# A change to a kernel

A Trainium2 kernel in raw Bass. Each change is traced through the code before it is run; then its result is given, and at the end why.

## The inputs

From the reference program:

~~~python
D_MODEL = 1024
BATCH = 1
SEQ = 512
DEPTH = 2
CTX_LEN = 256
GRID_W = 64
N_MIXERS = 4
MLP_HIDDEN = 4 * D_MODEL
N_MOD = 6
NORM_EPS = 1e-6
NEG_INF = -1e30
ATTN_HEADS = 16
ATTN_KV_HEADS = 4
ATTN_GROUP = ATTN_HEADS // ATTN_KV_HEADS
HEAD_DIM = D_MODEL // ATTN_HEADS
WINDOW = 128
ATTN_BLOCK = 128
ROPE_BASE = 10000.0
ROPE_AXIS_DIM = HEAD_DIM // 2
ROPE_FREQS = ROPE_AXIS_DIM // 2
GLA_HEADS = 4
GLA_KEY_DIM = D_MODEL // 2
GLA_VAL_DIM = D_MODEL
GLA_DK = GLA_KEY_DIM // GLA_HEADS
GLA_DV = GLA_VAL_DIM // GLA_HEADS
GLA_GATE_RANK = 16
GLA_TAU = 16.0
SCAN_CHUNK = 64
RWKV_HEAD_SIZE = 64
RWKV_HEADS = D_MODEL // RWKV_HEAD_SIZE
RWKV_DECAY_RANK = 64
RWKV_AAA_RANK = 64
RWKV_GATE_RANK = 128
RWKV_LN_EPS = 64e-5
L2_EPS = 1e-12
HGRN_EXPAND = 128
HGRN_HEADS = D_MODEL // HGRN_EXPAND
HGRN_FORGET_DIM = HGRN_HEADS * HGRN_EXPAND
HGRN_IN_DIM = D_MODEL // HGRN_HEADS
N_ATTN_LAYERS = (DEPTH + 3) // N_MIXERS
N_GLA_LAYERS = (DEPTH + 2) // N_MIXERS
DEPTH_2 = 1
CHUNK = 64
def setup_inputs(seed=0):
    out = dict(first_inputs(seed))
    for name, value in second_inputs(seed + 1).items():
        if name != "x":
            out[name + "_2"] = value
    return out
def setup_inputs(seed=0):
    import zlib
    import numpy as np
    out = dict(_drawn_inputs(seed))
    spreads = {}
    factors = {'g_post_mix': 3.098,
     'g_pre_mlp': 3.933,
     'g_post_mlp': 3.417,
     'attn_sink': 8.0,
     'gla_g_norm': 5.267,
     'mix_norm_gain_2': 5.508,
     'b_gate_2': 8.0,
     'q_gain_2': 8.0,
     'k_gain_2': 8.0,
     'rel_bias_2': 7.785,
     'ssm_lambda_re_2': 188.592,
     'ssm_lambda_im_2': 10.226,
     'ssm_log_step_2': 3.302,
     'ssm_b_re_2': 23.326,
     'ssm_b_im_2': 21.641,
     'ssm_c_re_2': 23.464,
     'ssm_c_im_2': 23.508,
     'b_glu_2': 36.629,
     'group_bias_2': 64.0,
     'expert_bias_2': 64.0,
     'ffn_norm_gain_2': 8.0}
    for name, (base, spread) in spreads.items():
        noise = np.random.default_rng([zlib.crc32(name.encode()), seed]).standard_normal(out[name].shape)
        drawn = base * np.exp(spread * noise) if base else spread * noise
        out[name] = jnp.asarray(drawn.astype(out[name].dtype))
    for name, factor in factors.items():
        out[name] = (out[name] * factor).astype(out[name].dtype)
    return out
~~~

## The kernel

This version passes the check below. Parts that the changes do not touch are left out, as marked.

~~~python
from contextlib import ExitStack
import concourse.bass as bass
import numpy as np
from concourse import mybir
F32 = mybir.dt.float32
FR = mybir.dt.float32r
I32 = mybir.dt.int32
ALU = mybir.AluOpType
ACT = mybir.ActivationFunctionType
AX = mybir.AxisListType
P = 128
D = 1024
KT = D // P
LAT, CTX = 512, 256
# ... lines 15 to 23 left out
RING, WRING, BANKS = 4, 2, 4
# ... lines 25 to 28 left out
CELLS = 7
ERING = 8
ROUTE_STEPS = (12, 16, 25, 39, 58, 60)
# ... lines 32 to 51 left out
    def dense(name, col, which=0, row=0):
# ... lines 53 to 87 left out
        dense("gla_w_o", t * P)
    for i in range(MLP_STEPS):
        for t in range(KT):
            dense("w_mlp_in", (8 * i + t) * P, 1)
        for t in range(KT):
            dense("w_mlp_out", t * P, 1, i * D)
    for t in range(4):
        dense("w_in_2", 1536 + t * P)
    for half in range(2):
        for t in (2 * half, 2 * half + 1):
            dense("w_in_2", t * P)
            dense("w_in_2", 512 + t * P)
        for t in (2 * half, 2 * half + 1):
            dense("w_in_2", 1024 + t * P)
    for t in range(16):
        dense("w_in_2", 2048 + t * P)
    for t in range(2):
        dense("w_glu_2", 2 * t * P)
    for t in range(KT):
        dense("w_branch_2", t * P)
    for t in range(KT):
        dense("w_out_2", t * P)
    for g in range(EXPERT_GROUPS):
        for e in range(EXPERTS_PER):
            for name in ("w_e_gate_2", "w_e_up_2"):
                for t in range(2):
                    dense(name, t * P, EXPERTS_PER * g + e)
        for t in range(KT):
            dense("w_e_down_2", t * P, 0, g * D)
    return tiles
class At:
    def __init__(self, kinds):
        self.kinds = kinds
        self.u = self.d = self.n = 0
        self.it = None
        self.per = (0, 0, 0)
    def enter(self, it, u, d, n):
        self.it, self.per = it, (u, d, n)
    def leave(self, trips):
        self.u += (trips - 1) * self.per[0]
        self.d += (trips - 1) * self.per[1]
        self.n += (trips - 1) * self.per[2]
        self.it, self.per = None, (0, 0, 0)
    def next_dense(self):
        self.u += 1
        self.d += 1
        self.to_dense()
    def to_dense(self):
        while self.u < len(self.kinds) and not self.kinds[self.u]:
            self.u += 1
    def _times(self, static, per, mod):
        if self.it is None or per == 0:
            return static
        assert per % mod == 0
        return self.it * (per // mod) + static
    def tile(self, add=1):
        return self._times(self.u // RING + add, self.per[0], RING)
    def landed(self):
        if self.it is None:
            return 16 * (self.u // RING + 1)
        return self.it * (16 * (self.per[0] // RING)) + 16 * (self.u // RING + 1)
    def dense(self, add):
        return self._times(self.d + add, self.per[1], 1)
    def group(self, add=1):
        return self._times(self.n + add, self.per[2], 1)
    def bank_uses(self):
        return self._times(self.n // BANKS, self.per[2], BANKS)
def parts_of(tokens):
    return [(0, LAT, 0), (LAT, T, 1)] if tokens == T else [(0, LAT, 0)]
def halves_of(tokens):
    return [(0, LAT, 0), (LAT, T, 1)] if tokens == T else [(0, 256, 0), (256, 512, 0)]
def cuts_of(tokens):
    return [(0, 384), (384, 768)] if tokens == T else [(0, 512)]
def backbone_kernel(nc, a, out_d):
    ctx = ExitStack()
    kinds = [t[0] for t in schedule()]
    NRING = len(kinds) - EXPERT_GROUPS * GROUP_TILES
    RING_USES = [len(range(i, NRING, RING)) for i in range(RING)]
    DENSE_SPLITS = sum(kinds[:NRING])
    QUADS = []
# ... lines 168 to 173 stand in the diff
            if name not in sem_cache:
                sem_cache[name] = ctx.enter_context(nc.semaphore(name))
            return sem_cache[name]
        def sb(stack, name, shape, dt=F32):
            return stack.enter_context(nc.sbuf_tensor(name, shape, dt))
        X = sb(ctx, "X", [P, KT, T])
        with ExitStack() as s0:
            PT = sb(s0, "PT", [P, PT_RING, 512])
            QB = sb(s0, "QB", [P, 2, 4, P], FR)
            SPREAD = sb(s0, "SPREAD", [P, 4, P])
            RC = sb(s0, "RC", [P, 2, 2, P])
            RCT = sb(s0, "RCT", [64, 512])
            RCS = sb(s0, "RCS", [64, 16])
            OU = sb(s0, "OU", [P, 2, 2, P])
        with ExitStack() as s7:
            PAIRS = sb(s7, "PAIRS", [P, KT, T])
        with ExitStack() as s9:
            G = sb(s9, "G", [P, 2, CELLS, KT, P], FR)
            MW0 = sb(s9, "MW0", [P, 2, 4, TILE], FR)
            HT = sb(s9, "HT", [P, 2, KT, P], FR)
        HH = sb(ctx, "HH", [P, KT, T], FR)
        HL = sb(ctx, "HL", [P, KT, T], FR)
        with ExitStack() as s8:
            A2F = sb(s8, "A2F", [P, 2, KT, T])
        A2 = sb(ctx, "A2", [P, 2, KT, T], FR)
        AH, AL = A2[:, 0, :, :], A2[:, 1, :, :]
        with ExitStack() as s11:
            MRAW = sb(s11, "MRAW", [P, ERING, TILE])
        RAW = sb(ctx, "RAW", [P, RING, TILE])
        WH = sb(ctx, "WH", [P, WRING, TILE], FR)
        WL = sb(ctx, "WL", [P, WRING, TILE], FR)
        TQ = sb(ctx, "TQ", [P, 2, T])
        TR = sb(ctx, "TR", [P, T])
        VECS = sb(ctx, "VECS", [P, NVEC])
        ROWS = sb(ctx, "ROWS", [P, NROW])
        CONST = sb(ctx, "CONST", [P, 4 * P])
        MOD = sb(ctx, "MOD", [P, 96, 2])
        MODT = sb(ctx, "MODT", [P, 20, 2])
        AMP = sb(ctx, "AMP", [P, 4, KT, 2])
        GATE = sb(ctx, "GATE", [P, 4, KT, 2])
        EPSV = sb(ctx, "EPSV", [P, 1])
        QUARTER = sb(ctx, "QUARTER", [P, 2])
        SSMP = sb(ctx, "SSMP", [P, 13, 16])
        NIL = sb(ctx, "NIL", [P, 1])
        IDENT, ONES, SWAP, HALVES = (CONST[:, i * P:(i + 1) * P] for i in range(4))
        def s6_small():
            return (3 * KT * 20 + 14 * 16 + 64 + 8 + 8 + P + 16 + 16 + 24 + 32 + 8 + 8 + 8 + 40 + 40 + 32 + 80 + 24)
        def vec(name, i=0, n=1):
            at = VEC[name][0] + i
            return VECS[:, at:at + n]
        with ExitStack() as s1:
            KDH = sb(s1, "KDH", [P, KV_HEADS, T], FR)
            KDL = sb(s1, "KDL", [P, KV_HEADS, T], FR)
            VF = sb(s1, "VF", [P, T // P, KV_HEADS, 2 * HD])
            COND = sb(s1, "COND", [P, 2, D])
            MPROD = sb(s1, "MPROD", [P, D])
            COS = sb(s1, "COS", [P, LAT])
            SIN = sb(s1, "SIN", [P, LAT])
            BAND = sb(s1, "BAND", [P, 3 * P])
            BANDF = sb(s1, "BANDF", [P, 2, P], FR)
            IDF = sb(s1, "IDF", [P, P], FR)
            TOP = sb(s1, "TOP", [P, 2, GROUP])
            SHIFT = sb(s1, "SHIFT", [P, 2, GROUP], FR)
            SINKS = sb(s1, "SINKS", [P, GROUP, GROUP])
            PICK = sb(s1, "PICK", [P, P], FR)
            DELTA = sb(s1, "DELTA", [P, 2, GROUP, GROUP])
            NEGSINK = sb(s1, "NEGSINK", [P, KV_HEADS, GROUP])
            SINKD = sb(s1, "SINKD", [P, KV_HEADS, GROUP, GROUP])
            COLS = sb(s1, "COLS", [P, 2])
        with ExitStack() as s3:
            QT = sb(s3, "QT", [P, LAT])
            KEYS = sb(s3, "KEYS", [P, 2, T])
            VT = sb(s3, "VT", [P, T // P, GLA_DV])
            B = sb(s3, "B", [P, 2, T])
            BC = sb(s3, "BC", [P, T])
            QD = sb(s3, "QD", [P, 2, LAT])
            KI = sb(s3, "KI", [P, 2, LAT])
            KEF = sb(s3, "KEF", [P, 2, T])
            KE = sb(s3, "KE", [P, T // P, P])
            O = sb(s3, "O", [P, 2, LAT])
# ... lines 254 to 277 left out
        with ExitStack() as s6:
# ... lines 279 to 294 left out
            GSLOT = sb(s6, "GSLOT", [P, CELLS, 5])
            WEIGHT = sb(s6, "WEIGHT", [P, CELLS, 4])
            LOGIT = sb(s6, "LOGIT", [P, 4, 20])
            GATES5 = sb(s6, "GATES5", [P, 4, 5])
            SEL = sb(s6, "SEL", [P, 4, CELLS * P], FR)
            MW1 = sb(s6, "MW1", [P, 2, 4, TILE], FR)
        with ExitStack() as s12:
            BEFORE = sb(s12, "BEFORE", [P, s6_small()])
            SELT = sb(s12, "SELT", [P, CELLS, LAT], FR)
# ... lines 304 to 318 left out
        def UT(t):
            return X[:, 2 * t:2 * t + 2, LAT:T]
        def quarters(x):
            return x.rearrange("p (a n) -> p a n", n=256)
        def QUERIES(h):
            return X[:, 6:8, LAT:T] if h % 2 else quarters(QT[:, :])
        def VALUES(h, m):
            return X[:, m, LAT:T] if h % 2 else VT[:, m, :]
# ... lines 327 to 378 left out
        def gla_bank(*name):
            return DP[:, GLA_AT[name] % BANKS, :]
        def gla_made(e, *name):
            e.wait_ge(mm_done, GLA_AT[name] + 1)
        def gla_free(*name):
            return bank_free[GLA_AT[name] % BANKS]
        def gla_read(e, *name):
            e.wait_ge(gla_free(*name), GLA_AT[name] // BANKS + 1)
# ... lines 387 to 400 left out
        LOGITS = X[0:40, 0:2, LAT:T]
        DP = ctx.enter_context(nc.psum_tensor("DP", [P, BANKS, 512], F32))
        XP = ctx.enter_context(nc.psum_tensor("XP", [P, 4, 512], F32))
# ... lines 404 to 410 left out
        bank_free = [sem(f"bank_read{i}") for i in range(BANKS)]
# ... lines 412 to 433 left out
        ROUTE_LOGITS, ROUTE_GROUP, ROUTE_CELLS, ROUTE_EXPERT, ROUTE_GATES, ROUTE_SLOTS = ROUTE_STEPS
        GATHER_GROUPS = 32
        expert_landed = raw_full + [sem(f"expert_landed{i}") for i in range(RING, ERING)]
        def bank(at):
            return at.n % BANKS
        def wait_group(e, at):
            e.wait_ge(mm_done, at.group())
        def wait_read(e, at, back=0):
            e.wait_ge(bank_free[(at.n - back) % BANKS], at._times((at.n - back) // BANKS + 1, at.per[2], BANKS))
        def split_high(act, at, nxt):
# ... lines 444 to 446 left out
            if at is not None and at.n:
# ... lines 448 to 474 left out
        def group_begin(pe, at):
            if at.n >= BANKS:
                pe.wait_ge(bank_free[at.n % BANKS], at.bank_uses())
        def tile_begin(pe, at):
            pe.wait_ge(raw_done[at.u % RING], at.tile())
        def feature_group(pe, at, xh, xl, cut, ready=None, ks=range(KT), wk=0):
            w = at.d % WRING
            group_begin(pe, at)
            for i, k in enumerate(ks):
                if ready is not None:
# ... lines 485 to 496 left out
        def feature_tiles_by_k(pe, at, xh, xl, cuts, ready, tiles=1, also=None):
# ... lines 498 to 506 left out
            for k in range(KT):
                ready(pe, k)
                if also is not None:
# ... lines 510 to 530 left out
        def first_tiles(pe, at, nm, tokens, plan=((0, 0), (1, 0), (0, 1), (1, 1)), also=None):
# ... lines 532 to 540 left out
            for half, (a0, b0, s) in enumerate(halves_of(tokens)):
                for k in range(KT):
                    norm_wait(pe, nm, "low", KT * half + k + 1)
                    if also is not None:
# ... lines 545 to 552 left out
        def token_tiles(pe, at, tiles, n=1, xh=HH, xl=HL, first_done=None):
# ... lines 554 to 558 left out
            for m in range(tiles):
# ... lines 560 to 566 left out
                if m == 0 and first_done is not None:
# ... lines 568 to 669 left out
        def out_square(act, nm, tokens, k, half=None):
            a0, b0 = (0, tokens) if half is None else halves_of(tokens)[half][0:2]
# ... lines 672 to 674 left out
        def out_add(dve, nm, tokens, k, half=None):
            a0, b0 = (0, tokens) if half is None else halves_of(tokens)[half][0:2]
            n = k if half is None else KT - 2 + 2 * half + k - (KT - 2)
# ... lines 678 to 695 left out
        def out_terms(dve, nm, tokens, am, half, between=None):
            a0, b0, s = halves_of(tokens)[half]
            norm_wait(dve, nm, "rstd", 2 * half + 2)
            for k in range(KT + 1):
# ... lines 700 to 702 left out
                if k >= 1:
                    norm_wait(dve, nm, "term", KT * half + k)
                    dve.tensor_tensor(X[:, k - 1, a0:b0], X[:, k - 1, a0:b0], Y[:, k - 1, a0:b0], ALU.add
                                      ).then_inc(sem("norm_x"), 1)
                if between is not None:
                    between(k)
        def in_square(act, out, nm, tokens, half, k):
# ... lines 710 to 713 left out
            act.activation(TQ[:, k % 2, a0:b0], X[:, k, a0:b0], ACT.Square).then_inc(sem("norm_squared"), 1)
# ... lines 715 to 720 left out
        def in_scale(dve, nm, tokens, am, sh, half):
# ... lines 722 to 727 left out
            for k in range(KT):
                if k >= 2:
                    norm_wait(dve, nm, "low", KT * half + k - 1)
                dve.scalar_tensor_tensor(TQ[:, k % 2, a0:b0], X[:, k, a0:b0], am(k, s), TR[:, a0:b0], ALU.mult, ALU.mult
# ... lines 732 to 752 left out
        def after(name, per=1, base=0):
            return lambda e, k: e.wait_ge(sem(name), base + per * (k + 1))
        def Xk(tokens):
            return lambda k: X[:, k, 0:tokens]
# ... lines 757 to 776 left out
        def _(sp):
# ... lines 778 to 783 left out
            for k in range(KT):
                sp.dma_start(X[:, k, :], a["x"][:, k, :]).then_inc(sem(f"x_landed{k // 4}"), 16)
# ... lines 786 to 794 left out
            sp.wait_ge(sem("route"), ROUTE_CELLS)
            group_of = [sp.value_load(GROUP_OF[0:1, c:c + 1], min_val=0, max_val=EXPERT_GROUPS - 1) for c in range(CELLS)]
            for i in range(RING):
                sp.wait_ge(raw_done[i], RING_USES[i])
            for i, (c, kind) in enumerate(QUADS):
# ... lines 800 to 807 left out
            for k in range(KT):
                sp.wait_ge(sem("quad_read"), len(QUADS) + k + 1)
                sp.dma_start(out_d[:, k, :], X[:, k, 0:LAT]).then_inc(sem("stored"), 16)
            sp.wait_ge(sem("stored"), 16 * KT)
        @block.gpsimd
        def _(pool):
# ... lines 814 to 840 left out
            for c in range(CELLS):
                pool.tensor_scalar(SELT[:, c, :], DROW, SLOT[:, c:c + 1], None, ALU.is_equal).then_inc(sem("slots_picked"), 1)
        @block.tensor
        def _(pe):
# ... lines 845 to 928 left out
            for b in range(BANKS):
# ... lines 930 to 1023 left out
            def first_outputs(k):
                pe.wait_ge(sem("gla_low"), k + 1)
                for t in range(2):
                    last = three(pe, DP[:, (GLA_FIRST + len(GLA_AT) + t) % BANKS, :], WH[:, t, k * P:(k + 1) * P], WL[:, t, k * P:(k + 1) * P],
# ... lines 1028 to 1197 left out
            for b in range(BANKS):
# ... lines 1199 to 1260 left out
            def router_product(k):
# ... lines 1262 to 1265 left out
                if k == 0:
                    pe.matmul(XP[0:20, 0, :], RWHL[:, k, 0, :], AL[:, k, 0:LAT], start=False, stop=False)
                if k == KT - 1:
                    last.then_inc(sem("router_made"), 1)
            def token_turns(k):
                for h in range(2):
                    group_begin(pe, at)
                    for m in range(4):
                        last = pe.transpose(DP[:, bank(at), m * P:(m + 1) * P], (AH, AL)[h][:, k, m * P:(m + 1) * P].bitcast(F32), IDENT)
                    last.then_inc(mm_done, 1)
                    at.n += 1
            for t in range(KT):
                if t == 0:
                    feature_tiles_by_k(pe, at, HH, HL, c512, after("merged_low"))
                else:
                    feature_tile(pe, at, HH, HL, c512)
                if t >= 1:
                    if t == 1:
                        pe.wait_ge(sem("router_split"), 2)
                    router_product(t - 1)
            assert at.n == DENSE_GROUPS
            token_turns(0)
            router_product(KT - 1)
            norm_wait(pe, "ffn", "added", KT - 1)
            for m in range(4):
                last = pe.matmul(XP[:, 2, m:m + 1], TR[:, m * P:(m + 1) * P], ONES[:, 0:1], start=True, stop=True)
            last.then_inc(sem("norm_summed"), 1)
            pe.wait_ge(sem("router_split"), 3)
            for m in range(4):
                last = pe.transpose(XP[:, 0, m * 40:(m + 1) * 40], LOGITS[:, m // 2, m % 2 * P:m % 2 * P + P], IDENT[0:40, 0:40])
            last.then_inc(sem("router_made"), 1)
            token_turns(1)
            token_turns(2)
            pe.wait_ge(sem("route"), ROUTE_GROUP)
            pe.matmul(XP[:, 1, 0:16], TRI[:, :], RT[:, 3, 0:16], start=True, stop=True)
            pe.matmul(XP[:, 1, 16:32], ONES, RT[:, 3, 0:16], start=True, stop=True).then_inc(sem("router_made"), 1)
            for k in range(3, KT):
                token_turns(k)
            def slot_weights():
                pe.wait_ge(sem("tokens_selected"), 12)
                pe.matmul(XP[:, 2, :].rearrange("p (m n) -> p m n", n=P), ONES, DIAG, start=True, stop=True).then_inc(sem("router_made"), 1)
                pe.wait_ge(sem("route"), ROUTE_GATES)
                for c in range(CELLS):
                    for m in range(4):
                        last = pe.matmul(XP[:, 3, 10 * c:10 * c + 10], SEL[:, m, c * P:(c + 1) * P],
                                         GATE10[:, m, :, :].rearrange("p h e -> p (h e)"), start=(m == 0), stop=(m == 3))
                last.then_inc(sem("router_made"), 1)
            for b in range(BANKS):
                wait_read(pe, at, b + 1)
            pe.wait_ge(sem("tokens_selected"), 8)
            for o, k in enumerate(GATHER_ORDER):
                if o == 5:
                    slot_weights()
                for h in range(2):
                    for a0, b0 in ((0, LAT), (LAT, CELLS * P)):
                        group_begin(pe, at)
                        for m in range(4):
                            last = pe.matmul(DP[:, bank(at), 0:b0 - a0], HTOK(k, h)[:, m * P:(m + 1) * P], SEL[:, m, a0:b0],
                                             start=(m == 0), stop=(m == 3))
                        last.then_inc(mm_done, 1)
                        at.n += 1
            for b in range(BANKS):
                wait_read(pe, at, b + 1)
            def quad(i, c, kind):
                pe.wait_ge(sem("expert_taken"), 4 * i + 4)
                if i >= BANKS:
                    pe.wait_ge(sem("quad_read"), i - BANKS + 1)
                if kind >= 4:
                    pe.wait_ge(sem("turned_low"), 2 * c + 2)
                out = DP[:, i % BANKS, :].rearrange("p (a n) -> p a n", n=P)
                for k in range(KT):
                    xh, xl = (G[:, h, c, k, :] if kind < 4 else HT[:, h, k, :] for h in range(2))
                    wh, wl = (MW(i, h)[:, :, k * P:(k + 1) * P] for h in range(2))
                    last = three(pe, out, xh, xl, wh, wl, k == 0, k == KT - 1)
                last.then_inc(sem("quad_made"), 1)
            def turn(c):
                pe.wait_ge(sem("hidden_made"), 4 * c + 4)
                if c:
                    pe.wait_ge(sem("turned_low"), 2 * c)
                for f in range(KT):
# ... lines 1346 to 1355 stand in the diff
            pe.wait_ge(sem("quad_read"), len(QUADS))
# ... lines 1357 to 1365 stand in the diff
        def _(act):
            at, nxt = At(kinds), At(kinds)
            nxt.to_dense()
            act.wait_ge(loads, 16 * NLOADS)
            act.wait_ge(sem("cond_landed"), 16)
            for s in range(2):
                act.activation(SIG[:, s, :], COND[:, s, :], ACT.Sigmoid).then_inc(cond_done, 1)
            act.wait_ge(cond_done, 5)
            for s in range(2):
                act.activation(COND_TURNED[:, :, s], DPF[:, s * D:(s + 1) * D:P], ACT.Copy).then_inc(cond_done, 1)
            def mod_copied(j, t):
                act.wait_ge(sem("mod_turned"), j + 1)
                act.sem_inc(raw_done[t % RING], 1)
                if j >= 2:
                    act.wait_ge(sem("mod_product"), j - 1)
                for half in range(2):
                    act.activation(WT(j)[:, 512 * half:512 * half + 512], DP[:, 2 * (j % 2) + half, :], ACT.Copy).then_inc(sem("mod_copied"), 1)
            def mod_kept(j, t):
                act.wait_ge(sem("mod_product"), j + 1)
                act.activation(MODT[:, t, :], XP[:, 2 + j % 2, 0:2], ACT.Copy).then_inc(sem("mods_kept"), 1)
            for k in range(KT):
                if k < len(TURNED_MODS):
                    mod_copied(k, TURNED_MODS[k])
                act.wait_ge(sem(f"x_landed{k // 4}"), 64)
                norm_square(act, "pre0", Xk(T), T, k)
                if 0 < k <= len(TURNED_MODS):
                    mod_kept(k - 1, TURNED_MODS[k - 1])
            split_high(act, None, nxt)
            split_high(act, None, nxt)
            act.wait_ge(sem("eps_set"), 2)
            norm_rstd(act, "pre0", T)
            act.dma_start(COS[:, :], a["rope"][:, 0:LAT]).then_inc(rope_loads, 16)
            act.dma_start(SIN[:, :], a["rope"][:, LAT:2 * LAT]).then_inc(rope_loads, 16)
            act.dma_start(BAND[:, :], a["rope"][:, 2 * LAT:]).then_inc(rope_loads, 16)
            norm_high(act, "pre0", T, shift(0, 0))
            at.u = 16
            def copy_group(out, scale=1.0):
                wait_group(act, at)
                act.activation(out, DP[:, bank(at), 0:384] if out.shape[-1] == 384 else DP[:, bank(at), 0:out.shape[-1]],
                               ACT.Copy, scale=scale).then_inc(bank_free[bank(at)], 1)
                at.n += 1
            def copy_feature(r, scale):
                if r >= 2:
                    act.wait_ge(sem("rope_low"), rope_splits(r - 2))
                for c in range(2):
                    copy_group(TQ[:, r % 2, 384 * c:384 * c + 384], scale)
                at.u += 1
                at.d += 1
            def rope_high(r):
                act.wait_ge(sem("rope_done"), r + 1)
                if r >= 2:
                    for e in range(2):
                        act.activation(A2[64 * e:64 * e + 64, e, r - 2, :], TQ[64 * e:64 * e + 64, r % 2, :], ACT.Copy
                                       ).then_inc(sem("rope_high"), 1)
                else:
                    for e in range(2):
                        for half in range(2):
                            act.activation(KDH[64 * half:64 * half + 64, 2 * r + e, :], TQ[64 * e:64 * e + 64, r % 2, :],
                                           ACT.Copy).then_inc(sem("rope_high"), 1)
            act.wait_ge(rope_loads, 48)
            act.activation(IDF[:, :], IDENT, ACT.Copy).then_inc(sem("band_ready"), 1)
            act.activation(BANDF[:, :, :], BAND[:, :].rearrange("p (b n) -> p b n", n=P)[:, 0:3:2, :], ACT.Copy
                           ).then_inc(sem("band_ready"), 1)
            act.wait_ge(sem("sink_steps"), 2)
            for g in range(KV_HEADS):
                act.activation(KDL[64:P, g, :], ONES[64:P, 0:1].to_broadcast((64, T)), ACT.Copy, scale=COLS[64:P, 0:1]
                               ).then_inc(sem("band_ready"), 1)
            split_high_behind(act, at, nxt, 2)
            copy_feature(0, 1.0)
            split_high_behind(act, at, nxt, 2)
            copy_feature(1, 1.0)
            for r in range(2, 10):
                rope_high(r - 2)
                if r > 2:
                    split_high(act, at, nxt)
                copy_feature(r, QUERY)
            split_high(act, at, nxt)
            rope_high(8)
            for m in range(T // P):
                wait_group(act, at)
# ... lines 1446 to 1891 left out
            for t in range(KT):
# ... lines 1893 to 1897 left out
                act.activation(AH[:, t, 0:LAT], X[:, t, 0:LAT], ACT.Copy, scale=vec("ffn_gain", t)).then_inc(sem("norm_high"), 1)
                norm_square(act, "ffn", Xk(LAT), LAT, t)
                at.n, at.u, at.d = at.n + 1, at.u + 1, at.d + 1
            act.wait_ge(sem("router_made"), 1)
# ... lines 1902 to 1910 left out
                    act.wait_ge(sem("route"), ROUTE_LOGITS)
# ... lines 1912 to 1918 left out
            for o, k in enumerate(GATHER_ORDER):
                if o == 2:
                    act.wait_ge(sem("route"), ROUTE_EXPERT)
                    act.activation(RT[:, 6, 0:16], RT[:, 6, 0:16], ACT.Exp).then_inc(sem("route_exp"), 1)
                    act.preload_act_table(ACT.Silu)
                for h in range(2):
                    for a0, b0 in ((0, 4), (4, CELLS)):
                        wait_group(act, at)
                        act.activation(G[:, h, a0:b0, k, :], DP[:, bank(at), 0:P * (b0 - a0)].rearrange("p (c n) -> p c n", n=P),
# ... lines 1928 to 1930 left out
                if o == 5:
                    act.wait_ge(sem("router_made"), 4)
                    act.activation(DROW, XP[:, 2, :], ACT.Copy).then_inc(sem("route_exp"), 1)
            def quad_left(i, c, kind):
                act.wait_ge(sem("quad_made"), i + 1)
                if kind < 4:
# ... lines 1937 to 1939 left out
                    if n == 0:
                        act.wait_ge(sem("route"), ROUTE_SLOTS)
                    act.activation(SILU(n), DP[:, i % BANKS, 0:256], ACT.Silu, scale=GSLOT[:, c, 4:5]).then_inc(sem("expert_silu"), 1)
                else:
                    at_k = 4 * (kind - 4)
                    act.activation(G[:, 0, c, at_k:at_k + 4, :].rearrange("p k n -> p (k n)"), DP[:, i % BANKS, :], ACT.Copy
# ... lines 1946 to 1951 left out
            for i, (c, kind) in enumerate(QUADS):
                if i:
                    quad_left(i - 1, *QUADS[i - 1])
                if kind == 1 and c:
                    turned_high(c - 1)
                if kind == 4 and c == CELLS - 1:
                    turned_high(c)
                if 2 <= i + 1 < len(QUADS):
# ... lines 1960 to 1963 left out
        def _(dve):
# ... lines 1965 to 1967 left out
            def sink_constants():
# ... lines 1969 to 1972 left out
                dve.tensor_reduce(COLS[:, 0:1], IDENT[:, 64:68], AX.X, ALU.max).then_inc(sem("sink_steps"), 1)
# ... lines 1974 to 2059 left out
            def maxima(n, g, b, near):
                w, q = P * (len(near) + 2), n % 2
                for c in range(GROUP):
                    i = 4 * n + c
                    dve.wait_ge(sem("scored"), i + 1)
                    dve.tensor_reduce(TOP[:, q, c:c + 1], DPF[:, i % 2 * 1024 + 768 - w:i % 2 * 1024 + 768], AX.X, ALU.max
# ... lines 2066 to 2129 left out
            def boundary(out, nm, tokens, g, am, sh, y_add=None, between=None):
                for half, k in PAIR[0:2]:
                    if y_add is not None:
# ... lines 2133 to 2135 left out
                if y_add is not None:
                    y_add(KT - 2, 1)
                out_add(dve, out, tokens, KT - 2, 1)
                def last_half(k):
                    if k == 0 and y_add is not None:
# ... lines 2141 to 2147 left out
                if between is not None:
# ... lines 2149 to 2482 left out
            def maxima2(u):
# ... lines 2484 to 2495 left out
                dve.tensor_reduce(st[:, 0:2].unsqueeze(2), SS[:, u % 2, :, 0:w], AX.X, ALU.min).then_inc(sem("shift_ready2"), 1)
# ... lines 2497 to 2638 left out
            def add_to_x(t):
                dve.tensor_tensor(X[:, t, 0:LAT], DP[:, bank(at), :], X[:, t, 0:LAT], ALU.add
# ... lines 2641 to 2643 left out
                ins.then_inc(sem("route"), 1)
                steps[0] += 1
                dve.wait_ge(sem("route"), steps[0])
            for t in range(KT):
# ... lines 2648 to 2654 left out
                dve.scalar_tensor_tensor(AL[:, t, 0:LAT], X[:, t, 0:LAT], vec("ffn_gain", t), AH[:, t, 0:LAT].bitcast(F32),
# ... lines 2656 to 2676 left out
            def first_of(src, top, out):
                route(dve.tensor_tensor(r4(out), r4(src), over4(top), ALU.is_ge))
                route(dve.tensor_tensor(r4(out), r4(out), pref, ALU.mult))
                route(dve.tensor_reduce(r1(13), r4(out), AX.X, ALU.max))
                route(dve.tensor_tensor(r4(out), r4(out), over4(13), ALU.is_ge))
            dve.wait_ge(sem("router_made"), 2)
# ... lines 2683 to 2691 left out
            route(dve.tensor_reduce(r1(2), r4(0), AX.X, ALU.max))
# ... lines 2693 to 2697 left out
            dve.wait_ge(sem("router_made"), 3)
            route(dve.tensor_copy(COUNT[:, :, :].rearrange("p m g -> p (m g)"), XP[:, 1, 16:32]))
            route(dve.tensor_reduce(GROUPS.unsqueeze(2), COUNT[:, :, :].rearrange("p m g -> p g m"), AX.X, ALU.add))
            route(dve.tensor_tensor(ABOVE[:, 0:4, :], GROUPS.unsqueeze(2).to_broadcast((P, 4, 4)),
                                    IOTA[:, 0:LAT:P].unsqueeze(1).to_broadcast((P, 4, 4)), ALU.is_gt))
            route(dve.tensor_reduce(WHOLE.unsqueeze(2), ABOVE[:, 0:4, :], AX.X, ALU.add))
            route(dve.tensor_tensor_scan(UPTO, ONES[:, 0:4], WHOLE, 0.0, ALU.mult, ALU.add))
            route(dve.tensor_tensor(START, UPTO, WHOLE, ALU.subtract))
            route(dve.tensor_tensor(ABOVE[:, :, 0:3], IOTA[:, 0:8].unsqueeze(2).to_broadcast((P, 8, 3)),
                                    START[:, 1:4].unsqueeze(1).to_broadcast((P, 8, 3)), ALU.is_ge))
            route(dve.tensor_reduce(GROUPF[:, :].unsqueeze(2), ABOVE[:, :, 0:3], AX.X, ALU.add))
            route(dve.tensor_copy(GROUP_OF[:, :], GROUPF[:, :]))
            assert steps[0] == ROUTE_CELLS
            route(dve.tensor_scalar(OFF[:, 0, :], START, float(P), None, ALU.mult))
            for m in range(1, 4):
                route(dve.tensor_tensor(OFF[:, m, :], OFF[:, m - 1, :], COUNT[:, m - 1, :], ALU.add))
            route(dve.tensor_tensor(COUNT[:, :, :].rearrange("p m g -> p (m g)"), XP[:, 1, 0:16],
                                    OFF[:, :, :].rearrange("p m g -> p (m g)"), ALU.add))
            route(dve.tensor_tensor(COUNT[:, :, :], COUNT[:, :, :], r4(3), ALU.mult))
            route(dve.tensor_reduce(DEST.unsqueeze(2), COUNT[:, :, :], AX.X, ALU.add))
            route(dve.tensor_scalar(ROWAT, DEST, -float(LAT), None, ALU.add))
            for m in range(4):
                dve.tensor_scalar(SEL[:, m, 0:LAT], IOTA[:, :], DEST[:, m:m + 1], None, ALU.is_equal).then_inc(sem("tokens_selected"), 1)
                dve.tensor_scalar(SEL[:, m, LAT:CELLS * P], IOTA[:, 0:CELLS * P - LAT], ROWAT[:, m:m + 1], None, ALU.is_equal
                                  ).then_inc(sem("tokens_selected"), 1)
            for m in range(4):
                dve.tensor_scalar(DIAG[:, m, :], IDENT, DEST[:, m:m + 1], None, ALU.mult).then_inc(sem("tokens_selected"), 1)
            elg = EL[:, :, :].rearrange("p m (g e) -> p (m g) e", g=4)
            ohg = RT[:, 3, 0:16].unsqueeze(2).to_broadcast((P, 16, 4))
            route(dve.tensor_tensor(elg, elg, ohg, ALU.mult))
            el = EL[:, :, :].rearrange("p m (g e) -> p m g e", g=4)
            route(dve.tensor_tensor(r4(4), el[:, :, 0, :], el[:, :, 1, :], ALU.add))
            route(dve.tensor_tensor(r4(5), el[:, :, 2, :], el[:, :, 3, :], ALU.add))
            route(dve.tensor_tensor(r4(4), r4(4), r4(5), ALU.add))
            route(dve.tensor_reduce(r1(7), r4(4), AX.X, ALU.max))
            route(dve.tensor_tensor(r4(6), r4(4), over4(7), ALU.subtract))
            assert steps[0] == ROUTE_EXPERT
            first_of(4, 7, 8)
            route(dve.scalar_tensor_tensor(RT[:, 9, 0:16], RT[:, 8, 0:16], NEG, RT[:, 4, 0:16], ALU.mult, ALU.add))
            route(dve.tensor_reduce(r1(10), r4(9), AX.X, ALU.max))
            first_of(9, 10, 11)
            route(dve.tensor_tensor(r4(8), r4(8), r4(11), ALU.add))
            dve.wait_ge(sem("route_exp"), 2)
            route(dve.tensor_reduce(r1(2), r4(1), AX.X, ALU.add))
            route(dve.tensor_tensor(r4(6), r4(6), r4(8), ALU.mult))
            route(dve.tensor_reduce(r1(7), r4(6), AX.X, ALU.add))
            route(dve.tensor_tensor(r1(7), r1(7), r1(2), ALU.mult))
            route(dve.reciprocal(r1(10), r1(7)))
            route(dve.tensor_tensor(GATES5[:, :, 0:4], r4(6), over4(10), ALU.mult))
            route(dve.tensor_copy(GATE10[:, :, 0, :], GATES5[:, :, :]))
            route(dve.tensor_tensor(GATE10[:, :, 1, :], GATES5[:, :, :], GATE10[:, :, 0, :].bitcast(F32), ALU.subtract))
            assert steps[0] == ROUTE_GATES
            def expert_low(i, t):
                j = 4 * i + t
                dve.wait_ge(hi_done, DENSE_SPLITS + j + 1)
                dve.tensor_tensor(MW(i, 1)[:, t, :], MRAW[:, j % ERING, :], MW(i, 0)[:, t, :].bitcast(F32), ALU.subtract
                                  ).then_inc(sem("expert_taken"), 1)
            def quad_left(i, c, kind):
                if kind < 4:
                    n = 4 * c + kind
                    dve.wait_ge(sem("expert_silu"), n + 1)
                    if c and kind == 0:
                        dve.wait_ge(sem("hidden_turned"), 2 * c)
                    dve.scalar_tensor_tensor(HID[:, 256 * kind:256 * kind + 256], DP[:, i % BANKS, 256:512], WEIGHT[:, c, kind:kind + 1],
                                             SILU(n), ALU.mult, ALU.mult).then_inc(sem("hidden_made"), 1)
                    dve.sem_inc(sem("quad_read"), 1)
                else:
                    at_k = 4 * (kind - 4)
                    dve.wait_ge(sem("out_high"), 2 * c + kind - 3)
                    high, low = (G[:, h, c, at_k:at_k + 4, :].rearrange("p k n -> p (k n)") for h in range(2))
                    dve.tensor_tensor(low, DP[:, i % BANKS, :], high.bitcast(F32), ALU.subtract).then_inc(sem("quad_read"), 1)
            def turned_low(c):
                for half in range(2):
                    dve.wait_ge(sem("turned_high"), 2 * c + half + 1)
                    high, low = (HT[:, h, 4 * half:4 * half + 4, :].rearrange("p f n -> p (f n)") for h in range(2))
                    dve.tensor_tensor(low, XP[:, half, :], high.bitcast(F32), ALU.subtract).then_inc(sem("turned_low"), 1)
            for t in range(4):
                expert_low(0, t)
            dve.wait_ge(sem("router_made"), 5)
            route(dve.tensor_reduce(GSLOT[:, :, :], XP[:, 3, 0:10 * CELLS].rearrange("p (c h e) -> p c e h", h=2, e=5), AX.X, ALU.add))
            route(dve.tensor_tensor(WEIGHT[:, :, :], GSLOT[:, :, 0:4], GSLOT[:, :, 4:5].to_broadcast((P, CELLS, 4)), ALU.mult))
# ... lines 2779 to 2784 stand in the diff
                if kind == 1 and c:
                    turned_low(c - 1)
                if kind == 4 and c == CELLS - 1:
                    turned_low(c)
# ... lines 2789 to 2795 stand in the diff
def feature_major(v):
    return np.ascontiguousarray(v.reshape(-1, P).T)
def kernel(**inputs):
    import concourse.bacc as _bacc
    from concourse.bass_utils import run_bass_kernel_spmd as _run
    x = {k: np.ascontiguousarray(v) for k, v in inputs.items()}
    w = {
        "w_mod": x["w_mod"], "attn_w_qkv": x["attn_w_qkv"], "attn_w_o": x["attn_w_o"], "w_mlp_in": x["w_mlp_in"],
        "w_mlp_out": x["w_mlp_out"], "gla_w_in": x["gla_w_in"], "gla_w_o": x["gla_w_o"], "w_in_2": x["w_in_2"],
        "w_branch_2": x["w_branch_2"], "w_out_2": x["w_out_2"], "w_e_gate_2": x["w_e_gate_2"][0],
        "w_e_up_2": x["w_e_up_2"][0], "w_e_down_2": x["w_e_down_2"].reshape(1, -1, D),
    }
    tiles = schedule()
    stream = np.zeros((len(tiles), P, TILE), np.float32)
    for i, (_, name, which, row, col) in enumerate(tiles):
        if name == "w_glu_2":
            two = x[name][0][:, col:col + 2 * P].reshape(4, P, 2, P)
            stream[i] = two.transpose(1, 2, 0, 3).reshape(P, TILE)
        elif name == "w_mod":
            stream[i] = w[name][which, :, col:col + P].T
        else:
            stream[i] = w[name][which, row:row + D, col:col + P].reshape(KT, P, P).transpose(1, 0, 2).reshape(P, TILE)
    gla_bias = x["gla_gate_bias"][0].reshape(2, 4, P).transpose(2, 1, 0).reshape(P, 8)
    vec = np.concatenate([
        feature_major(x["b_mod"]), feature_major(x["g_pre_mix"]),
        feature_major(x["g_post_mix"]), feature_major(x["g_pre_mlp"]), feature_major(x["g_post_mlp"]), gla_bias,
        feature_major(x["gla_g_norm"]), feature_major(x["mix_norm_gain_2"]), feature_major(x["b_gate_2"]),
        np.tile(x["q_gain_2"][0], 2)[:, None], np.tile(x["k_gain_2"][0], 2)[:, None], feature_major(x["ssm_d_2"]),
        feature_major(x["b_glu_2"]), feature_major(x["ffn_norm_gain_2"]), feature_major(x["ssm_lambda_re_2"]),
        feature_major(x["ssm_lambda_im_2"]), feature_major(np.repeat(x["ssm_log_step_2"][0], HD)),
    ], axis=1)
    row = np.concatenate([x["attn_sink"][0], x["group_bias_2"][0], x["expert_bias_2"][0]])
    row = np.ascontiguousarray(np.broadcast_to(row[None], (P, NROW)))
    cond = np.ascontiguousarray(np.broadcast_to(np.stack([x["c"][0], x["c_ctx"]])[None], (P, 2, D)))
    i = np.arange(P)
    const = np.concatenate([np.eye(P), np.ones((P, P)), i[:, None] == (i ^ 16)[None], (i[:, None] // HD) == (i[None] // HD)],
                           axis=1).astype(np.float32)
    pos = np.arange(LAT)
    inv = np.float32(10000.0) ** (-np.arange(16, dtype=np.float32) * np.float32(2.0) / np.float32(32))
    r = i % HD
    where = np.where((r // 32 == 0)[:, None], (pos // HD)[None], (pos % HD)[None]).astype(np.float32)
    angle = where * inv[r % 16][:, None]
    sign = np.where(r % 32 < 16, -1.0, 1.0)[:, None]
    j = np.arange(3 * P)
    band = np.where(np.abs(j[None] - P - i[:, None]) <= P, 0.0, NEG)
    rope = np.concatenate([np.cos(angle), sign * np.sin(angle), band], axis=1).astype(np.float32)
    same = (i[:, None] // CHUNK) == (i[None] // CHUNK)
    causal = np.stack([same & (i[:, None] <= i[None]), same & (i[:, None] >= i[None])], axis=1).astype(np.float32)
    gla_down = np.zeros((P, KT, 64), np.float32)
    gla_up = np.zeros((64, 512), np.float32)
    for d in range(2):
        gla_down[:, :, 32 * d:32 * d + 16] = x["gla_w_gate_down"][0, d].reshape(KT, P, 16).transpose(1, 0, 2)
        gla_up[32 * d:32 * d + 16] = x["gla_w_gate_up"][0, d]
    c = np.arange(LAT)
    distance = np.clip(i[:, None] - c[None] + 384, -63, 256) + 63
    rel = x["rel_bias_2"][0][:, distance].reshape(4, 2, P, LAT).transpose(0, 2, 1, 3)
    ssm = np.zeros((16, P, 4, P), np.float32)
    for t in range(16):
        for g in range(2):
            group, at = 2 * t + g, 32 * (t % 4) + 16 * g
            states = slice(HD * g, HD * g + HD)
            for z, (b, cc) in enumerate([("ssm_b_re_2", "ssm_c_re_2"), ("ssm_b_im_2", "ssm_c_im_2")]):
                ssm[t, at:at + 16, z, states] = x[b][0, group].T
                ssm[t, states, 2 + z, at:at + 16] = x[cc][0, group].T
    router = np.concatenate([x["w_group_router_2"][0], x["w_expert_router_2"][0]], axis=1)
    select = np.zeros((P, 4, P), np.float32)
    for e in range(4):
        select[e, e] = 1.0
    both = np.concatenate([x["x"][0], x["ctx"][0]], axis=0)
    arrays = {
        "stream": stream, "cond": cond, "vec": np.ascontiguousarray(vec), "row": row, "const": const, "rope": rope,
        "causal": causal, "gla_down": gla_down.reshape(P, 512), "gla_up": gla_up,
        "rel": np.ascontiguousarray(rel), "ssm": ssm, "select": select,
        "iota": np.ascontiguousarray(np.broadcast_to(np.arange(LAT, dtype=np.float32)[None], (P, LAT))),
        "router": np.ascontiguousarray(router.reshape(KT, P, 20).transpose(1, 0, 2).reshape(P, KT * 20)),
        "x": np.ascontiguousarray(both.T.reshape(KT, P, T).transpose(1, 0, 2)),
    }
    nc = _bacc.Bacc("TRN2", target_bir_lowering=False, num_devices=1, dynamic_dma_scratch_size=1024)
    args = {name: nc.dram_tensor("in_" + name, v.shape, mybir.dt.from_np(v.dtype), kind="ExternalInput").ap()
            for name, v in arrays.items()}
# ... lines 2876 to 2879 left out
~~~

## The check

Each version is built for the chip and then run in the instruction-level simulator with its race detector on. The run must end, and the outputs must be finite and agree with the reference within bounds. A version can fail by a data race, a semaphore race, a deadlock, NaN or inf, wrong values, a read of memory that it has not written, or a refusal by the build. The simulator fills memory that was never written with NaN and refuses most reads of bytes that still belong to an earlier tile. The race detector takes semaphore waits and drains, with what follows from them, as order. Queue order serves between TensorE's matmuls and transposes, except in the row-tile case below; on another engine it does not order a compute instruction's write after an earlier compute instruction's read, whatever the distance. It also counts as data races, when nothing orders them, two engines on one PSUM bank and 32-partition quadrant, reads included; two matmuls from different row tiles of one tiling mode into one bank and quadrant; and two Pool instructions in which different Q7 cores both read or both write the same 16 partitions, the cores being counted from each operand's start partition. A wait on an engine's compute instruction covers its earlier compute instructions. Most reads of SBUF or PSUM bytes last written under another tensor's name are refused, padding included.

## Change 1, to the kernel above

~~~diff
--- before.py
+++ after.py
@@ -168,6 +168,11 @@
     for c in range(CELLS):
         QUADS += [(c, 0), (c, 1)] + [(c - 1, 4), (c - 1, 5)] * (c > 0) + [(c, 2), (c, 3)]
     QUADS += [(CELLS - 1, 4), (CELLS - 1, 5)]
+    EARLY = 4
+    EARLY_BEGIN = QUADS.index((EARLY - 1, 5)) + 1
+    def early_product(i):
+        k = (i - EARLY_BEGIN) // 2
+        return k if i >= EARLY_BEGIN and (i - EARLY_BEGIN) % 2 == 0 and k < KT else None
     with ctx:
         sem_cache = {}
         def sem(name):
@@ -1346,10 +1351,24 @@
                     last = pe.transpose(XP[:, f // 4, f % 4 * P:f % 4 * P + P], HID[:, f * P:(f + 1) * P], IDENT)
                     if f % 4 == 3:
                         last.then_inc(sem("hidden_turned"), 1)
+            def early_cells(k):
+                if k == 0:
+                    pe.wait_ge(sem("slots_picked"), EARLY)
+                    pe.wait_ge(sem("route"), ROUTE_SLOTS)
+                    pe.wait_ge(sem("quad_read"), EARLY_BEGIN)
+                if k >= 2:
+                    pe.wait_ge(sem("tokens_selected"), 12 + k - 1)
+                for c in range(EARLY):
+                    for h in range(2):
+                        last = pe.matmul(XP[:, 2 + k % 2, :], G[:, h, c, k, :], SELT[:, c, :], start=(c == 0 and h == 0),
+                                         stop=(c == EARLY - 1 and h == 1))
+                last.then_inc(sem("router_made"), 1)
             for i, (c, kind) in enumerate(QUADS):
                 if kind == 4 and c == CELLS - 1:
                     turn(c)
                 quad(i, c, kind)
+                if early_product(i) is not None:
+                    early_cells(early_product(i))
                 if kind == 0 and c:
                     turn(c - 1)
             pe.wait_ge(sem("slots_picked"), CELLS)
@@ -1357,9 +1376,9 @@
             for k in range(KT):
                 if k >= BANKS:
                     pe.wait_ge(sem("quad_read"), len(QUADS) + k - BANKS + 1)
-                for c in range(CELLS):
+                for c in range(EARLY, CELLS):
                     for h in range(2):
-                        last = pe.matmul(DP[:, k % BANKS, :], G[:, h, c, k, :], SELT[:, c, :], start=(c == 0 and h == 0),
+                        last = pe.matmul(DP[:, k % BANKS, :], G[:, h, c, k, :], SELT[:, c, :], start=(c == EARLY and h == 0),
                                          stop=(c == CELLS - 1 and h == 1))
                 last.then_inc(sem("quad_made"), 1)
         @block.scalar
@@ -2779,6 +2798,9 @@
             assert steps[0] == ROUTE_SLOTS
             for t in range(4):
                 expert_low(1, t)
+            def early_added(k):
+                dve.wait_ge(sem("router_made"), 5 + k + 1)
+                dve.tensor_tensor(X[:, k, 0:LAT], XP[:, 2 + k % 2, :], X[:, k, 0:LAT], ALU.add).then_inc(sem("tokens_selected"), 1)
             for i, (c, kind) in enumerate(QUADS):
                 if i:
                     quad_left(i - 1, *QUADS[i - 1])
@@ -2789,7 +2811,10 @@
                 if 2 <= i + 1 < len(QUADS):
                     for t in range(4):
                         expert_low(i + 1, t)
+                if i and early_product(i - 1) is not None:
+                    early_added(early_product(i - 1))
             quad_left(i, c, kind)
+            dve.wait_ge(sem("tokens_selected"), 12 + KT)
             for k in range(KT):
                 dve.wait_ge(sem("quad_made"), len(QUADS) + k + 1)
                 dve.tensor_tensor(X[:, k, 0:LAT], DP[:, k % BANKS, :], X[:, k, 0:LAT], ALU.add).then_inc(sem("quad_read"), 1)
~~~

### Trace

1. Hunks in order.
 - Constants: EARLY = 4, EARLY_BEGIN, and `early_product(i)`, a map from quad index to k.
 - PE: `early_cells(k)` reads G cells 0..3 and SELT, writes XP bank 2 + k%2, waits on slots_picked, route, quad_read and tokens_selected, and increments router_made. It is called after `quad(i, c, kind)`.
 - PE final loop: cells 4..6 only, with `start` moved to c == EARLY.
 - DVE: `early_added(k)` waits on router_made, adds XP bank 2 + k%2 into X[:, k, 0:LAT], and increments tokens_selected.
 - DVE loop: calls `early_added` at the end of iteration i for product i-1, then waits for tokens_selected 12 + KT before the final adds.

2. Indices. QUADS 0..3 are (0,0)..(0,3). Cell c ≥ 1 takes six entries from 6c-2: (c,0), (c,1), (c-1,4), (c-1,5), (c,2), (c,3). Cell 4 starts at 22, so (3,4) is 24 and (3,5) is 25, and EARLY_BEGIN = 26. Cell 6 ends at 39, and (6,4), (6,5) are 40 and 41, for a length of 42. Products fall at i = 26, 28, ..., 40, so k = 0..7. All eight fit. On DVE the last one is called when i-1 = 40, that is at i = 41, which is inside the loop.

3. Is G of cells 0..3 complete at product 0? PE waits `quad_read` ≥ 26. Each quad adds one: kind < 4 by `dve.sem_inc(sem("quad_read"), 1)`, kind ≥ 4 on the low-part subtract. Quad 25 is the 26th. Its DVE subtract follows a wait on `out_high` ≥ 2*3+5-3 = 8, so ACT's high parts of cells 0..3 are behind it as well.

4. Could a bare `sem_inc` from quad 26 fill the count in place of quad 25's subtract? Quad 26 is already issued on PE when the wait begins, so this has to be asked. The Trainium skill warns that a sequencer-only increment is no completion signal. Here, `expert_low(27, t)` and the wait on expert_silu lie between the two on DVE. The original `quad(29)` rests on the same threshold: `pe.wait_ge(sem("quad_read"), i - BANKS + 1)` is 26 at i = 29, and it protects quad 25's bank read by that very subtract. It can be issued with quads 26..28 outstanding. So that order of increments already has to hold for bank 1, and the new wait asks for the same count and the same instruction. Some residue stays, because how `sem_inc` is emitted is not printed.

5. SELT. Pool writes cells in order, each with an increment of slots_picked, and `pe.wait_ge(sem("slots_picked"), EARLY)` covers cells 0..3. Only cells 0..3 are read early; the full wait for CELLS stays before the final loop. SELT overlays SEL's bytes, but Pool's writes must already follow SEL's readers in the kernel that passes. Pool's own waits (lines 814 to 840) are left out. From what is printed, its inputs DROW (ACT at o == 5) and SLOT precede the quads, so nothing shown delays it past quad 26.

6. XP banks 2 and 3: who used them last? Bank 3 held slot_weights, read by DVE's GSLOT reduce. PE waits `route` ≥ ROUTE_SLOTS = 60, which comes after that reduce and the WEIGHT product. Bank 2 held the DIAG product, read by ACT's `act.activation(DROW, XP[:, 2, :], ACT.Copy)`. Pool's SELT compare reads DROW, so it lies after that copy, and PE lies after Pool. Product 1 has no wait of its own, but bank 3 is covered by product 0's waits on the same engine. `turn` writes XP[:, f // 4], banks 0 and 1 only, and `turned_low` reads XP[:, half], the same two. No bank is shared with the new traffic.

7. Reuse of the two banks. Product k overwrites the bank of k-2. Product 2 waits 13, product 7 waits 18. `early_added(0)` brings tokens_selected from 12 to 13 and `early_added(5)` brings it to 18. Each wait names exactly the read it needs. The eight matmuls of one k are consecutive, with one start and one stop, so no other group opens in that bank meanwhile.

8. Semaphore counts. router_made before the loop: KT-1 product 1, logit transposes 2, TRI/ONES 3, DIAG 4, weights 5. Product k makes 6 + k, and DVE waits `5 + k + 1`. All increments are PE's. tokens_selected: 8 from SEL, 4 from DIAG, then one per `early_added`, all DVE's. The old waits (PE 8 and 12, ACT 1 and 4, DVE 2, 3 and 5) are passed before product 0 can run, since it waits for route 60 and for SELT.

9. Deadlock? PE at 26: quad 26 needs expert_taken 108, from `expert_low(26, t)` in DVE iteration 25. Product 0 then needs quad_left(25), first in DVE iteration 26; its quad was issued before. DVE reaches `early_added(0)` at the end of iteration 27, after `expert_low(28)`. At i = 28, kind 0: PE runs quad 28, product 1, turn(4). DVE iteration 29 runs quad_left(28), turned_low(4), expert_low(30), early_added(1), and PE's product 1 precedes turn(4). At i = 30, product 2 needs early_added(0) from iteration 27. At the end, i = 40: turn(6), quad 40, product 7 needing early_added(5) from DVE iteration 37. DVE iteration 41 does quad_left(40), then early_added(7). PE never waits on a DVE step that sits behind an unissued PE step.

10. X. `early_added` reads and writes X[:, k, 0:LAT] in place. Earlier readers are ACT's AH copy and square and DVE's AL subtract; their products went through PE's token turns and norm sums, which precede router_made 6. The overlays in X use columns LAT:T. The final add reads what early_added wrote on the same engine, and the Trainium skill says a DVE read after write needs a semaphore. `dve.wait_ge(sem("tokens_selected"), 12 + KT)` = 20 supplies it for all k. SP's stores still wait on quad_read 42 + k + 1, which only the final adds raise.

11. Values and legality. XP takes cells 0..3, DP takes cells 4..6, and both are added to X: the former sum of seven cells, split in two. The first final matmul has c == EARLY, so start is set once per k. Operands are FR G [128,128] and FR SELT [128,512] into one full bank. The DVE add has a single PSUM input. No SBUF is added.

12. Weighing. No fault follows from the printed lines. The riskiest new access is the early read of G low for cell 3 at product 0, closed by `pe.wait_ge(sem("quad_read"), EARLY_BEGIN)`; next is the overwrite of XP bank 2 after the DROW copy, closed through slots_picked. What remains uncertain is Pool's unseen waits. The forecast is a pass.

Verdict before the run: it passes the check (chance of passing: 87 in 100).

### Result

The version failed with a semaphore race.

~~~text
SemaphoreRace: DVE (I-24170) increments semaphore 128:quad_read from 26 to 27 and is not ordered after PE (I-14541)'s wait for it >= 26, which can be met by DVE (I-24159) (incremented it to 26) and also by this update: on hardware the wait may pass after either.
~~~

## Trying a fix

PE's wait for `quad_read` >= 26 is the new one in `early_cells(0)`. DVE I-24159 is quad 25's low-part subtract, raising the count to 26; I-24170 is quad 26's bare `dve.sem_inc(sem("quad_read"), 1)`, raising it to 27. That bare increment follows the subtract's issue, not its completion, so it may fill the count first. Step 4 raised this but cleared it by quad 29. There PE has passed `turn(4)`, whose `hidden_made` >= 20 covers both increments; product 0 comes before that. The repair can use a completion increment behind the subtract. DVE iteration 26 runs `quad_left(25)`, then `expert_low(27, t)`, ending at `expert_taken` 112. PE's next quad needs that count anyway, so waiting for it avoids a new DVE stall.

~~~diff
--- before.py
+++ after.py
@@ -1356,5 +1356,5 @@
                     pe.wait_ge(sem("slots_picked"), EARLY)
                     pe.wait_ge(sem("route"), ROUTE_SLOTS)
-                    pe.wait_ge(sem("quad_read"), EARLY_BEGIN)
+                    pe.wait_ge(sem("expert_taken"), 4 * EARLY_BEGIN + 8)
                 if k >= 2:
                     pe.wait_ge(sem("tokens_selected"), 12 + k - 1)
~~~

The count is 4 * 26 + 8 = 112, the same as `quad(27)` waits for. Every `expert_taken` increment is attached to a DVE subtract in order, so none can stand in for an earlier one, and G's low parts through cell 3 are covered. The wait moves forward past product 0 only, and `expert_low(27)` needs nothing from that product, so a deadlock is unlikely. A second fault, hidden by the first in the XP or X traffic, remains the main risk. Chance of passing: 88 in 100.

The patched version passed the check.

The run confirms that product 0's wait was the fault and that no second one was hidden behind it; a chip did not run it. The patch cures: `expert_low(27, t)` follows quad 25's subtract on DVE, and its increments come from engine instructions. A count of 109 would already do. Product 0 gives up its overlap with those four subtracts; all eight early products stay. No other printed wait needs mending.

## Why change 1 failed

The deciding rule is the check's: on a semaphore raised 1 at a time, unless earlier waits already prove the count, an increment that a wait did not count must be ordered after the wait, or after the increments counted. Before the change, quad 29's `expert_taken` wait for 120 already put the count at 28.

A chip could be harmed. The Trainium skill's PSUM page says the sequencer waits only for dispatch, so a bare increment can pass while the subtract still writes `G`. Not run.

The trace in hindsight. Step 4 asked the right question and closed it wrongly. It took `pe.wait_ge(sem("quad_read"), i - BANKS + 1)` at i = 29 as proof that the order "already has to hold", and said quad 29 "can be issued with quads 26..28 outstanding".

It never looked at the wait printed just before that one. `pe.wait_ge(sem("expert_taken"), 4 * i + 4)` is 120 there, and `expert_low(29, t)` runs in DVE iteration 28, after `quad_left(27)`. Only quad 28 can still be unread. At product 0 the last such wait was quad 26's, for 108, which covers only `quad_left(24)`, so the precedent did not carry over.

The step also cited the skill's warning about sequencer increments, then set it aside with "some residue stays". The four `expert_low(27, t)` between the two increments are merely dispatched ahead of the `sem_inc`; they do not show that the subtract finished. Nor does the wait on `expert_silu`, which the step also named: it waits for ACT's work on quad 26, not for DVE's subtract. The patched version has PE wait for the completion of those same four.

Step 3 was right that quad 25's increment is the 26th in program order, but it took the wait as met by that increment alone. Step 12 repeated this when it called the early read of cell 3's low part "closed by" the same wait.

To carry over. When a new wait reuses a semaphore that is raised both by engine instructions and by a bare `sem_inc`, check that the waits just before it already prove the count, or that every bare increment the wait does not count is ordered after the wait or after the completion of the increments it counts; a like threshold elsewhere proves nothing until the waits just before it are compared.
